# A change to a kernel

A Trainium2 kernel in raw Bass. Each change is traced through the code before it is run; then its result is given, and at the end why.

## The inputs

From the reference program:

~~~python
D_MODEL = 1024
BATCH = 1
SEQ = 512
DEPTH = 1
EPS = 1e-6
CONV_CH = 512
CONV_K = 31
N_HEADS = 8
HEAD_DIM = 64
ATT_W = N_HEADS * HEAD_DIM
N_IDX_HEADS = 4
IDX_DIM = 64
TOPK_MAX = 256
Q_BLOCK = 128
NUM_BUCKETS = 32
MAX_DISTANCE = 128
SSM_HEADS = 8
SSM_HEAD_DIM = 64
SSM_INNER = SSM_HEADS * SSM_HEAD_DIM
SSM_GROUPS = 2
SSM_STATE = 128
SSM_CONV_K = 4
SSM_XBC = SSM_INNER + 2 * SSM_GROUPS * SSM_STATE
CHUNK = 128
D_MIX = CONV_CH + ATT_W + SSM_INNER
COL_SIZES = [CONV_CH, CONV_CH,
             ATT_W, ATT_W, ATT_W,
             N_IDX_HEADS * IDX_DIM, IDX_DIM, N_IDX_HEADS,
             SSM_INNER, SSM_XBC, SSM_HEADS]
SPLITS = [int(v) for v in np.cumsum(COL_SIZES)[:-1]]
D_IN = int(sum(COL_SIZES))
D_FF = 2816
FFN_CONV_K = 3
kernel_name = "hybrid_conv_dsa_ssd_block"
_drawn_inputs = setup_inputs
def setup_inputs(seed: int = 0) -> dict:
    key = jax.random.key(seed)
    ks = jax.random.split(key, 24)
    f32 = jnp.float32
    nrm = lambda k, shape, scale: jax.random.normal(k, shape, f32) * scale
    gain = lambda k, shape: 1.0 + 0.05 * jax.random.normal(k, shape, f32)
    dt0 = jnp.exp(jax.random.uniform(ks[14], (DEPTH, SSM_HEADS), f32, math.log(1e-3), math.log(1e-1)))
    return {
        "x": jax.random.normal(ks[0], (BATCH, SEQ, D_MODEL), f32),
        "rel_bias": nrm(ks[1], (NUM_BUCKETS, N_HEADS), 0.1),
        "norm_mix_g": gain(ks[2], (DEPTH, D_MODEL)),
        "w_in": nrm(ks[3], (DEPTH, D_MODEL, D_IN), D_MODEL ** -0.5),
        "conv_dw_w": nrm(ks[4], (DEPTH, CONV_K, CONV_CH), CONV_K ** -0.5),
        "conv_dw_b": nrm(ks[5], (DEPTH, CONV_CH), 0.02),
        "conv_ln_g": gain(ks[6], (DEPTH, CONV_CH)),
        "conv_ln_b": nrm(ks[7], (DEPTH, CONV_CH), 0.02),
        "q_norm_g": gain(ks[8], (DEPTH, HEAD_DIM)),
        "k_norm_g": gain(ks[9], (DEPTH, HEAD_DIM)),
        "ssm_conv_w": nrm(ks[10], (DEPTH, SSM_CONV_K, SSM_XBC), SSM_CONV_K ** -0.5),
        "ssm_conv_b": nrm(ks[11], (DEPTH, SSM_XBC), 0.02),
        "dt_bias": dt0 + jnp.log(-jnp.expm1(-dt0)),
        "a_log": jnp.log(jax.random.uniform(ks[12], (DEPTH, SSM_HEADS), f32, 1.0, 16.0)),
        "d_skip": gain(ks[13], (DEPTH, SSM_HEADS)),
        "ssm_norm_g": gain(ks[15], (DEPTH, SSM_INNER)),
        "w_out": nrm(ks[16], (DEPTH, D_MIX, D_MODEL), D_MIX ** -0.5),
        "norm_ffn_g": gain(ks[17], (DEPTH, D_MODEL)),
        "w_up": nrm(ks[18], (DEPTH, D_MODEL, 2 * D_FF), D_MODEL ** -0.5),
        "ffn_conv_w": nrm(ks[19], (DEPTH, FFN_CONV_K, 2 * D_FF), FFN_CONV_K ** -0.5),
        "ffn_conv_b": nrm(ks[20], (DEPTH, 2 * D_FF), 0.02),
        "w_down": nrm(ks[21], (DEPTH, D_FF, D_MODEL), D_FF ** -0.5),
    }
def setup_inputs(seed=0):
    import zlib
    import numpy as np
    out = dict(_drawn_inputs(seed))
    spreads = {}
    factors = {'rel_bias': 7.377,
     'conv_dw_b': 4.379,
     'conv_ln_g': 2.891,
     'conv_ln_b': 8.0,
     'q_norm_g': 8.0,
     'k_norm_g': 8.0,
     'ssm_conv_b': 3.871,
     'd_skip': 4.747,
     'ffn_conv_b': 4.471}
    for name, (base, spread) in spreads.items():
        noise = np.random.default_rng([zlib.crc32(name.encode()), seed]).standard_normal(out[name].shape)
        drawn = base * np.exp(spread * noise) if base else spread * noise
        out[name] = __import__('jax').numpy.asarray(drawn.astype(out[name].dtype))
    for name, factor in factors.items():
        out[name] = (out[name] * factor).astype(out[name].dtype)
    return out
~~~

## The kernel

This version passes the check below. Parts that the changes do not touch are left out, as marked.

~~~python
from contextlib import ExitStack
import numpy as np
import concourse.bass as bass
from concourse import mybir
ALU = mybir.AluOpType
ACT = mybir.ActivationFunctionType
AX_X = mybir.AxisListType.X
F32 = mybir.dt.float32
F32R = mybir.dt.float32r
BF16 = mybir.dt.bfloat16
P = 128
SEQ, DM = 512, 1024
NT = SEQ // P
KD = DM // P
EPS = 1e-6
CONV_CH, CONV_K = 512, 31
NH, HD = 8, 64
NPAIR = NH // 2
NIH, ID = 4, 64
TOPK = 128
NBUCKET, MAXDIST = 32, 128
SH, SP_, SG, SK = 8, 64, 2, 4
D_FF, FK = 2816, 3
NF = D_FF // P
COLS = np.cumsum([0, CONV_CH, CONV_CH, 512, 512, 512, NIH * ID, ID, NIH, 512, 1024, SH])
C_CA, C_CG, C_Q, C_K, C_V, C_IQ, C_IK, C_IW, C_Z, C_XBC, C_DT = [int(v) for v in COLS[:-1]]
MASKED = -3.0e38
TAKEN = -3.3e38
NG = 640
R_CB, R_LG, R_LB, R_SW, R_SB, R_FB = 0, 4, 8, 12, 44, 52
R_QG, R_KG = 96, 97
R_SG = 98
N_ROW0 = 102
R_CW = N_ROW0
R_FW = R_CW + CONV_K * 4
N_PRM = R_FW + FK * 2 * NF
MIX_TILE = {"att": 4, "conv": 0, "ssm": 8}
CHUNKS = [("conv", 0), ("iq", 0), ("conv", 1)]
# ... lines 39 to 46 left out
ND = 2 * NP2
NRAW, NHI, NPART, AHEAD = 4, 3, 5, 4
NSLOT = 2
PE_MASK = LOGIT = SEGACT = True
UNIT_AT = [0, 1, 2, 3, 4, 6, 7, 9, 11, 13, 15, 17, 19, 21, 23, 25]
BF_CONSTS = 3
def bucket_onehot():
    n = np.maximum(np.arange(NG) - (P - 1), 0)
    nf = np.maximum(n, 1).astype(np.float32)
    half = NBUCKET // 2
    large = half + (np.log(nf / np.float32(half)) / np.float32(np.log(MAXDIST / half))
                    * np.float32(NBUCKET - half)).astype(np.int32)
    b = np.where(n < half, n, np.minimum(large, NBUCKET - 1))
    return (np.arange(NBUCKET)[:, None] == b[None, :]).astype(np.float32)
FILL = {6: "aa", 7: "aaa", 8: "aaa", 10: "1121", 11: "1212", 12: "31213", 14: "2131",
# ... lines 62 to 67 left out
POOL_SLOTS = {1: {15: 1, 16: 2, 21: 2, 22: 1, 23: 2, 24: 2, 29: 2, 30: 2, 31: 1, 32: 2, 33: 2,
                  34: 1, 35: 2, 36: 1, 37: 2, 38: 2, 39: 1, 40: 2, 41: 1},
              2: {43: 1, 44: 2, 45: 1, 46: 2, 47: 2, 48: 1, 49: 2, 50: 1, 51: 2, 52: 2, 53: 1,
                  54: 2, 55: 1, 56: 2, 57: 2, 58: 1, 59: 2, 60: 2, 61: 1, 62: 1}}
LN_SLOTS = (66, 66, 67, 67)
LNT_SLOTS = (69, 69, 70, 70)
CLO_SLOTS = (70, 70, 71, 71)
LATE_LO = CHUNKS.index(("out", ("att", 1)))
SSD_SLOTS = (68, 72, 76, 80)
DW_POOL = (1, 2)
POOL_COLS = 640
POOL_LO = []
def turn_banks(b):
    return 1 if 2 * P * (b + 1) <= 512 else 2
def make_plan():
    slots = [[("mg", n // 4, n % 4)] for n in range(4 * UP0)]
    front = [[] for _ in slots]
    def put(n, *steps):
        slots[n] += steps
    fill = [[] for _ in slots]
# ... lines 88 to 94 left out
    def spread(steps, a, b):
        for i, st_ in enumerate(steps):
            fill[a + i * (b - a + 1) // len(steps)].append(st_)
    at = {c: 4 * n for n, c in enumerate(CHUNKS[:UP0])}
# ... lines 99 to 176 left out
        (g, half), t = CHUNKS[c // 4][1], c % 4
        put(c + 1, ("wo", g, half, t))
    last = 4 * UP0 - 1
# ... lines 180 to 189 left out
PLAN = [("sqx", 0), ("norm", 0), ("sqx", 1), ("sqx", 2), ("norm", 1), ("sqx", 3), ("norm", 2),
        ("norm", 3), ("hTev", 0), ("hTev", 1), ("hi", 0), ("hTev", 2), ("hTev", 3), ("hTlo", 0),
        ("hTlo", 1), ("hTlo", 2), ("hTlo", 3), ("lo", 0), ("wsplit",)] + make_plan()
HT_LAST = ("hT", NT - 1, 1)
# ... lines 194 to 196 left out
    def group(*key):
        nonlocal n
        acc.append(key)
        n += 1
        step[key] = n
# ... lines 202 to 275 left out
HIGH = []
# ... lines 277 to 284 left out
FFN_BANK = [(len(ACC) + i) % 4 for i in range(4)]
ROUND0 = [(len(ACC) + i) // 4 for i in range(4)]
RING = {}
for ring, groups, first, count in (("acc", ACC, 0, 4), ("aux", AUX, 4, 3), ("out", OUT, 7, 1)):
    for n, g in enumerate(groups):
        RING[g] = (ring, n, first + n % count, n // count)
PAIR_BANK = [(7, 4), (5, 6), tuple(FFN_BANK[0:2]), tuple(FFN_BANK[2:4])]
FIRST = (("m6", 1, 0), ("m2", 0, 2), ("m4", 2, 3), ("m1", 3, 1))
SECOND = (("m5", 2, 0), ("m3", 0, 2), ("m7", 1, 1))
DRAINS = [(len(ACC) + 3 - b) // 4 for b in range(4)]
DRAINS += [sum(RING[g][2] == b for g in AUX) for b in (4, 5, 6)] + [len(OUT)]
def build(nc, x, rel_bias, norm_mix_g, w_in, conv_dw_w, conv_dw_b, conv_ln_g, conv_ln_b, q_norm_g,
          k_norm_g, ssm_conv_w, ssm_conv_b, dt_bias, a_log, d_skip, ssm_norm_g, w_out, norm_ffn_g,
          w_up, ffn_conv_w, ffn_conv_b, w_down, onehot, out):
    x, out = x[0], out[0]
    w_in, w_out, w_up, w_down = w_in[0], w_out[0], w_up[0], w_down[0]
    gdram = nc.dram_tensor("distance_table", (NH, NG), F32, kind="Internal").ap()
    wsums = nc.dram_tensor("weight_sums", (NP2 * P, 2560), F32, kind="Internal").ap()
    with ExitStack() as ctx:
        base = (nc.sbuf_base + 63) // 64 * 64
        top = [base]
        def at(name, shape, dt, offset=None):
            size = (int(np.prod(shape[1:])) * (2 if dt == BF16 else 4) + 31) // 32 * 32
            if offset is None:
                offset = top[0]
                top[0] += size
            return nc.alloc_sbuf_tensor_at(name, shape, dt, offset=offset)
        def region(kb):
            o = top[0]
            top[0] += int(kb * 1024)
            return o
        K = 1024
# ... lines 317 to 324 left out
        ones = at("ones", [P, P], F32)
        prm = at("prm", [P, N_PRM], F32)
        st = at("stats", [P, 832], F32)
        wraw = at("w_raw", [P, NSLOT, 2048], F32)
        whi = at("w_hi", [P, NSLOT, 2048], F32R)
        wlo = at("w_lo", [P, NSLOT, 2048], F32R)
        h0 = top[0]
        hhi = at("h_hi", [P, KD, SEQ], F32R)
        hlo = at("h_lo", [P, KD, SEQ], F32R)
        r2 = region(16)
        mix0 = top[0]
        r1, r3, r4, r5, r6, r7, rs = (region(kb) for kb in (16, 16, 16, 10.5, 16, 16, 8))
        x_sb = at("x_in", [P, NT, DM], F32, r2)
        xn = at("x_normed", [P, NT, DM], F32, r6)
        rows = at("param_rows", [P, 4, P], F32, rs)
        gm_row = at("gm_row", [P, DM], F32, r3)
        ws_raw = at("small_raw", [P, KD, ID + 12], F32, r4)
        ws_hi = at("small_hi", [P, KD, ID + 12], F32R, r4 + 4608)
        ws_lo = at("small_lo", [P, KD, ID + 12], F32R, r4 + 9216)
        oneh = at("onehot_sb", [NBUCKET, NG], F32, r5)
        relb = at("relb", [NBUCKET, NH], F32, r5 + 2560)
        gsb = at("gsb", [NH, NG], F32, r5 + 3 * K)
        tbias = at("tbias", [P, NH, 512], F32, r2)
        iqT = at("iqT", [P, 2, SEQ], F32, r3)
        ikT = at("ikT", [P, SEQ], F32, r3 + 4 * K)
        iwT = at("iwdtT", [P, SEQ], F32, rs + 2 * K)
# ... lines 351 to 407 left out
        MIX = {"att": (att_hi, att_lo), "conv": (conv_hi, conv_lo), "ssm": (ssm_hi, ssm_lo)}
        free = [0]
        def col(n):
            free[0] += n
            return st[:, free[0] - n:free[0]]
# ... lines 413 to 432 left out
        bank = [ctx.enter_context(nc.psum_tensor(f"bank{b}", [P, 512], F32)) for b in range(8)]
        def sem(name):
            return ctx.enter_context(nc.semaphore(name))
        s_x = [sem(f"x_landed{t}") for t in range(NT)]
        s_const, s_rows, s_small, s_hbc, s_oneh = (
            sem(n) for n in ("consts_made", "rows_landed", "small_landed",
                             "head_params_landed", "onehot_landed"))
        s_gout, s_trev, s_x2, s_yout, s_gm, s_gf = (
            sem(n) for n in ("gtable_stored", "trev_landed", "x2_landed", "y_stored",
                             "gm_row_landed", "gf_row_landed"))
        w_landed = [sem(f"w_landed{n}") for n in range(NSLOT)]
        w_hi_ready, w_lo_ready = sem("w_hi_ready"), sem("w_lo_ready")
        pool_lo_ready = sem("pool_lo_ready")
        ws_hi_ready, ws_lo_ready = sem("ws_hi_ready"), sem("ws_lo_ready")
        acc_step, aux_done, out_done = sem("acc_step"), sem("aux_done"), sem("out_done")
        drained = [sem(f"drained{b}") for b in range(8)]
        dve_step, act_step, pool_step = sem("dve_step"), sem("act_step"), sem("pool_step")
        hi_evac = sem("hi_evac")
        ssq_ready, ms_ready, rstd_ready = sem("ssq_ready"), sem("ms_ready"), sem("rstd_ready")
        xn_ready = sem("xn_ready")
        glu_ready = sem("glu_ready")
        top_step = {b: sem(f"top_step{b}") for b in (1, 2, 3)}
# ... lines 455 to 487 left out
        def ps(*key):
            return bank[RING[key][2]]
        def finished(eng, *key):
            ring, n = RING[key][:2]
            if ring in ("acc", "out"):
                eng.wait_ge(acc_step if ring == "acc" else out_done, STEP[key])
            else:
                eng.wait_ge(aux_done, n + 1)
        def evacuated(eng, *key):
            eng.wait_ge(drained[RING[key][2]], RING[key][3] + 1)
        def drain(ins, *key):
            ins.then_inc(drained[RING[key][2]], 1)
        def claim(eng, *key):
            if RING[key][3]:
                eng.wait_ge(drained[RING[key][2]], RING[key][3])
        def tap(eng, j, i):
            c = R_CW + 4 * (CONV_K - 1 - i) + j
# ... lines 505 to 511 left out
                eng.wait_ge(dw_taps[j], i)
                eng.scalar_tensor_tensor(
                    out=u_acc[:, j, i:], in0=u_in[:, j, 0:SEQ - i], scalar=w,
                    in1=u_acc[:, j, i:], op0=ALU.mult, op1=ALU.add).then_inc(dw_taps[j], 1)
        def parts_of(p):
            a = part4[:, :, :] if p % NPART == NPART - 1 else part[:, p % NPART, :, :]
            return a[:, 0, :], a[:, 1, :]
        def width(p):
            return 2048 if p < NP2 else 1536
        def part_lo(eng, c, ready):
            cols = slice(0, POOL_COLS) if ready is pool_lo_ready else \
                slice(POOL_COLS if c in POOL_LO else 0, 2048)
            eng.wait_ge(w_hi_ready, c + 1)
            slot = c % NSLOT
            eng.tensor_tensor(wlo[:, slot, cols], wraw[:, slot, cols],
                              whi[:, slot, cols].bitcast(F32), ALU.subtract).then_inc(ready, 1)
        @block.sync
        def _(sp):
            def load(c):
# ... lines 531 to 534 left out
                        sp.wait_ge(pool_lo_ready, POOL_LO.index(c - NSLOT) + 1)
                slot = wraw[:, c % NSLOT, :]
                done = w_landed[c % NSLOT]
                if what in ("iq", "xbc", "z"):
                    c0 = {"iq": C_IQ, "xbc": C_XBC, "z": C_Z}[what] + 256 * i
                    src = w_in[:, c0:c0 + 256].rearrange("(k p) n -> p k n", p=P)
                    dst = slot.rearrange("p (k n) -> p k n", k=KD)
                    for a in (0, 4):
                        sp.dma_start(dst[:, a:a + 4], src[:, a:a + 4]).then_inc(done, 16)
                elif what in ("conv", "up"):
                    w, ca, cg = (w_in, C_CA, C_CG) if what == "conv" else (w_up, 0, D_FF)
                    dst = slot.rearrange("p (k s n) -> p k s n", k=KD, s=2)
                    for s, c0 in enumerate((cg, ca)):
                        src = w[:, c0 + P * i:c0 + P * i + P].rearrange("(k p) n -> p k n", p=P)
                        sp.dma_start(dst[:, :, s], src).then_inc(done, 16)
                else:
                    if what == "out":
                        src = w_out[P * MIX_TILE[i[0]]:P * (MIX_TILE[i[0]] + 4),
                                    512 * i[1]:512 * i[1] + 512]
# ... lines 554 to 558 left out
                    for a in (0, 2):
                        sp.dma_start(dst[:, a:a + 2], src[:, a:a + 2]).then_inc(done, 16)
            def put_rows(r, v):
                sp.dma_start(rows[r % P:r % P + v.shape[0], r // P, :], v).then_inc(s_rows, 16)
            def vec(v):
                return v.rearrange("o (r c) -> (o r) c", c=P)
# ... lines 565 to 573 left out
            for w, v in enumerate((dt_bias, a_log, d_skip)):
                sp.dma_start(hbc[:, w, :], v.to_broadcast([P, SH])).then_inc(s_hbc, 16)
            put_rows(R_CB, vec(conv_dw_b))
            put_rows(R_LG, vec(conv_ln_g))
# ... lines 578 to 590 left out
            for s in PLAN:
                if s[0] == "lo" and s[1] + NSLOT < UP0 + 2:
                    load(s[1] + NSLOT)
                elif s[0] == "gtab":
# ... lines 595 to 600 left out
                    sp.wait_ge(xn_ready, NT)
                    sp.dma_start(tbias[:, :, :], src).then_inc(s_trev, 16)
                elif s == ("xt", 0):
                    for e in range(2):
# ... lines 605 to 607 left out
                elif s == ("seg", 2):
                    sp.wait_ge(xd_ready, 6 * 2)
                    sp.dma_start(gf_row[:, :], norm_ffn_g.to_broadcast([P, DM])).then_inc(s_gf, 16)
            blocks = draw[1]
            def load_blocks(j):
                sp.dma_start(blocks[:, 0:1024], w_down[bass.ds(j * P, P), :]).then_inc(s_stage, 16)
                sp.dma_start(blocks[:, 1024:2048], w_down[bass.ds(j * P + NP2 * P, P), :])\
                    .then_inc(s_stage, 16)
            def store_sums(j):
                sp.wait_ge(w_sum_ready, j * 5 + 5)
                sp.dma_start(wsums[bass.ds(j * P, P), 0:1024], w_sum[:, :]).then_inc(s_sums, 16)
                sp.dma_start(wsums[bass.ds(j * P, P), 1024:2560], blocks[:, 0:1536])\
                    .then_inc(s_sums, 16)
            def load_up(n, s):
                c = UP0 + 2 + s
                sp.wait_ge(w_lo_ready, n * 2 + (c - NSLOT + 1))
                dst = wraw[:, c % NSLOT, :].rearrange("p (k s n) -> p k s n", k=KD, s=2)
                for v, c0 in enumerate((D_FF, 0)):
                    src = w_up[:, bass.ds(n * P + (c0 + P * (1 + NP2 * s)), P)]
                    sp.dma_start(dst[:, :, v], src.rearrange("(k p) n -> p k n", p=P))\
                        .then_inc(w_landed[c % NSLOT], 16)
            load_up(0, 0)
            sp.wait_ge(acc_step, STEP[("wo", "conv", 1, NT - 1)])
# ... lines 631 to 640 left out
            def load_down(p):
# ... lines 642 to 652 left out
                if p < NP2:
                    sp.dma_start(dst[:, 0:512], w_down[r0:r0 + P, 0:512]).then_inc(done, 16)
                    sp.dma_start(dst[:, 512:2048], wsums[r0:r0 + P, 0:1536]).then_inc(done, 16)
                else:
                    sp.dma_start(dst[:, 0:1024], wsums[r0:r0 + P, 1536:2560]).then_inc(done, 16)
                    sp.dma_start(dst[:, 1024:1536], w_down[r1_:r1_ + P, 512:1024]).then_inc(done, 16)
            def store(t, half):
                f = slice(512 * half, 512 * half + 512)
                sp.dma_start(out[P * t:P * t + P, f], x2[:, t, f]).then_inc(s_yout, 16)
# ... lines 662 to 674 left out
                store(t, half)
            sp.wait_ge(s_yout, 16 * 2 * NT)
        @block.gpsimd
        def _(pool):
            n_link = [0]
            def link(ins):
                n_link[0] += 1
                ins.then_inc(pool_step, 1)
                pool.wait_ge(pool_step, n_link[0])
            link(pool.memset(ident[:, :], 0.0))
            link(pool.affine_select(out=ident[:, :], in_=ident[:, :], compare_op=ALU.not_equal,
                                    fill=1.0, base=0, pattern=[[-1, P]], channel_multiplier=1))
            link(pool.memset(half_neg, -0.5))
            link(pool.memset(ones[:, :], 1.0))
            link(pool.affine_select(out=tri[:, :], in_=ones[:, :], compare_op=ALU.is_ge, fill=0.0,
                                    base=0, pattern=[[1, P]], channel_multiplier=-1))
            link(pool.memset(neg_l[:, :], 0.0))
            link(pool.affine_select(out=neg_q[:, :], in_=neg_l[:, :], compare_op=ALU.is_ge,
                                    fill=MASKED, base=0, pattern=[[-1, P]], channel_multiplier=1))
            link(pool.affine_select(out=neg_l[:, :], in_=neg_l[:, :], compare_op=ALU.is_ge,
                                    fill=MASKED, base=0, pattern=[[1, P]], channel_multiplier=-1))
            pool.sem_inc(s_const, 1)
            def inverse_root(out_, in_, ready):
                n = out_.free_size()
                pool.tensor_tensor(out_, in_, half_neg[:, 0:n], ALU.pow).then_inc(ready, 1)
# ... lines 700 to 737 left out
                    def per_head(ap):
                        return ap.unsqueeze(2).to_broadcast([P, SH, SP_])
# ... lines 740 to 764 left out
        def _(act):
            n_link = [0]
            def link(ins):
                n_link[0] += 1
                ins.then_inc(act_step, 1)
                act.wait_ge(act_step, n_link[0])
            def high(out_, in_):
                act.activation(out_, in_, ACT.Copy).then_inc(hi_evac, 1)
            def take(dst, *key):
                finished(act, *key)
                drain(act.activation(dst, ps(*key)[:, :], ACT.Copy), *key)
            def split_hi(c):
                act.wait_ge(w_landed[c % NSLOT], 32 * (c // NSLOT + 1))
                if c >= NSLOT:
                    act.wait_ge(acc_step, STEP[("chunk", c - NSLOT)])
                act.activation(whi[:, c % NSLOT, :], wraw[:, c % NSLOT, :], ACT.Copy)\
                    .then_inc(w_hi_ready, 1)
            act.dma_start(gm_row[:, :], norm_mix_g.to_broadcast([P, DM])).then_inc(s_gm, 16)
            act.wait_ge(s_const, 1)
            act.activation(warm[:, 0:1], half_neg[:, 0:1], ACT.Square)
            def norm_hi(dst, key, t):
                for g in range(2):
                    finished(act, key, t, g)
                    high(dst[:, 4 * g:4 * g + 4, P * t:P * t + P],
                         ps(key, t, g)[:, :].rearrange("p (k q) -> p k q", k=4))
            for s in PLAN:
                k = s[0]
# ... lines 792 to 807 left out
                elif k == "wsplit":
                    act.wait_ge(s_small, 48)
                    act.activation(ws_hi[:, :, :], ws_raw[:, :, :], ACT.Copy).then_inc(ws_hi_ready, 1)
                elif k == "ev":
                    _, what, i = s
# ... lines 813 to 833 left out
                elif s == ("dt", 0):
                    act.wait_ge(nx_ready, 1)
                    act.activation(dte, dte, ACT.Exp).then_inc(dte_ready, 1)
                    act.wait_ge(s_hbc, 48)
                    act.activation(aneg, hbc[:, 1, :], ACT.Exp).then_inc(dte_ready, 1)
                elif s == ("dt", 1):
                    act.wait_ge(dtu_ready, 1)
                    act.activation(dtl, dtu, ACT.Ln).then_inc(dtl_ready, 1)
                elif k == "hi":
                    split_hi(s[1])
                elif k == "idx":
                    _, b, h = s
                    i = (b - 1) * NIH + h
                    W = P * (b + 1)
                    finished(act, *s)
                    if i >= 2:
                        act.wait_ge(relu_used, i - 1)
                    act.activation(relu[:, i % 2, 0:W], ps(*s)[:, 0:W], ACT.Relu,
                                   scale=ID ** -0.5 * NIH ** -0.5)\
                        .then_inc(drained[RING[s][2]], 1)
                elif k == "qkev":
                    _, what, t = s
# ... lines 856 to 861 left out
                    act.activation(sqs[:, i % 2, :], ps(what, t)[:, :], ACT.Square)\
                        .then_inc(drained[RING[(what, t)][2]], 1)
                elif k == "qkT":
                    dst, g = (qT, R_QG) if s[1] == "q" else (kT, R_KG)
# ... lines 866 to 888 left out
                elif k == "share":
                    u = s[1]
                    W = P * (u // NPAIR + 1)
# ... lines 892 to 896 left out
                elif k == "evT":
                    _, u, b, e = s
                    W = P * (b + 1)
# ... lines 900 to 979 left out
                elif k == "lnT":
# ... lines 981 to 988 left out
                    act.activation(conv_hi[:, j, :].rearrange("p (t q) -> p t q", t=NT), v,
                                   ACT.Copy).then_inc(chi_ready, 1)
            act.wait_ge(s_const, 1)
            act.activation(warm[:, 1:2], half_neg[:, 0:1], ACT.Silu)
            def up_two(n, pair=False, last=False):
                for s in range(2):
                    c = UP0 + s + 1
                    if last and s == 1:
                        act.wait_ge(d_landed[0], 32)
                    else:
                        act.wait_ge(w_landed[c % NSLOT], n * 32 + 32 * (c // NSLOT + 1))
                    act.wait_ge(acc_step, n * 4 + (STEP0 + 2 * s))
                    act.activation(whi[:, c % NSLOT, :], wraw[:, c % NSLOT, :], ACT.Copy)\
                        .then_inc(w_hi_ready, 1)
                    act.wait_ge(gg_ready, n * 2 + (s + 1))
                    for v in range(2):
# ... lines 1005 to 1019 left out
                    if pair and s == 0:
# ... lines 1021 to 1025 left out
                        act.activation(hi[:, :, 768:1024], g_raw[:, bass.ds(n + (NP2 - 1), 1), 256:512],
                                       ACT.Copy).then_inc(ghi_ready, 1)
            def down_hi(p):
                act.wait_ge(d_landed[p % NRAW], 32 * (p // NRAW + 1))
                if p == 2:
                    act.wait_ge(acc_step, STEP0 + 2 * NF)
                else:
                    act.wait_ge(pair_done, p - NHI + 1)
                act.activation(dhi[p % NHI][:, 0:width(p)], draw[p % NRAW][:, 0:width(p)], ACT.Copy)\
                    .then_inc(w_hi_ready, 1)
            def parts_hi(p):
                act.wait_ge(g_sum_ready, 2 * p + 2)
                if p == AHEAD:
                    act.wait_ge(acc_step, STEP0 + 2 * NF)
                else:
                    act.wait_ge(pair_done, p - NPART + 1)
                hi, sums = parts_of(p)[0], gsum[p % 2]
                n = 768 if p < NP2 else 512
                act.activation(hi[:, 0:n], sums[:, 0:n], ACT.Copy).then_inc(ghi_ready, 1)
                plain = g_raw[:, p + NP2, 256:512] if p < NP2 else g_raw[:, p - NP2, 0:256]
                act.activation(hi[:, n:n + 256], plain, ACT.Copy).then_inc(ghi_ready, 1)
            up_two(0)
            with act.Fori(1, AHEAD + 1) as n:
# ... lines 1049 to 1052 left out
            act.activation(dhi[1][:, 1024:2048], draw[1][:, 1024:2048], ACT.Copy)\
                .then_inc(w_hi_ready, 1)
            for p in range(2, ND):
                down_hi(p)
                if AHEAD <= p + 2 < ND:
                    parts_hi(p + 2)
                if p == NP2 + 1:
                    for n, b in enumerate(PAIR_BANK[1] + PAIR_BANK[2]):
                        act.wait_ge(m_done, 2 + n + 1)
                        act.activation(kept[:, n, :], bank[b][:, :], ACT.Copy).then_inc(m_kept, 1)
        @block.vector
        def _(dve):
            n_link = [0]
            def link(ins):
                n_link[0] += 1
                ins.then_inc(dve_step, 1)
                dve.wait_ge(dve_step, n_link[0])
            def wait_high(key):
                dve.wait_ge(hi_evac, HIGH.index(key) + 1)
            def norm_lo(key, t):
                for g in range(2):
                    dve.wait_ge(hi_evac, HIGH.index((key, t, g)) + 1)
                    c = (slice(None), slice(4 * g, 4 * g + 4), slice(P * t, P * t + P))
                    drain(dve.tensor_tensor(hlo[c], ps(key, t, g)[:, :]
                                            .rearrange("p (k q) -> p k q", k=4),
                                            hhi[c].bitcast(F32), ALU.subtract), key, t, g)
            for s in PLAN:
                k = s[0]
                if k == "sqx":
                    t = s[1]
                    c = ssq[:, t:t + 1]
                    dve.wait_ge(ssq_ready, t + 1)
                    dve.tensor_scalar(c, c, 1.0 / DM, EPS, ALU.mult, ALU.add).then_inc(ms_ready, 1)
                elif k == "norm":
                    t = s[1]
                    if t == 0:
                        dve.wait_ge(s_gm, 16)
                    dve.wait_ge(rstd_ready, t + 1)
                    dve.scalar_tensor_tensor(out=xn[:, t, :], in0=x_sb[:, t, :],
                                             scalar=rstd[:, t:t + 1], in1=gm_row[:, :],
                                             op0=ALU.mult, op1=ALU.mult).then_inc(xn_ready, 1)
                elif k == "hTlo":
                    norm_lo("hT", s[1])
                elif k == "wsplit":
                    dve.tensor_scalar(ident_b[:, :], ident[:, :], 1.0, None, ALU.mult)\
                        .then_inc(bf_ready, 1)
                    dve.tensor_scalar(neg_qb[:, :], neg_q[:, :], 1.0, None, ALU.mult)\
                        .then_inc(bf_ready, 1)
                    dve.tensor_scalar(neg_lb[:, :], neg_l[:, :], 1.0, None, ALU.mult)\
                        .then_inc(bf_ready, 1)
                    dve.wait_ge(ws_hi_ready, 1)
# ... lines 1104 to 1130 left out
                    link(dve.scalar_tensor_tensor(out=dtv, in0=dtx, scalar=0.0, in1=dtv,
                                                  op0=ALU.max, op1=ALU.add))
                    dve.wait_ge(dte_ready, 2)
                    dve.scalar_tensor_tensor(
                        out=dta.rearrange("p (t h) -> p t h", h=SH),
                        in0=dtv.rearrange("p (t h) -> p t h", h=SH), scalar=-1.0,
                        in1=aneg.unsqueeze(1).to_broadcast([P, NT, SH]), op0=ALU.mult,
                        op1=ALU.mult).then_inc(dta_ready, 1)
                elif k == "lo":
                    part_lo(dve, s[1], w_lo_ready)
                elif k == "glu":
                    j = s[1]
                    evacuated(dve, "ca", j)
                    evacuated(dve, "cg", j)
                    dve.scalar_tensor_tensor(out=u_in[:, j, :], in0=u_acc[:, j, :], scalar=1.0,
                                             in1=u_in[:, j, :], op0=ALU.add, op1=ALU.mult)\
                        .then_inc(glu_ready, 1)
                elif k == "dw" and s[1] not in DW_POOL:
                    tap(dve, *s[1:])
                elif k == "idx":
                    _, b, h = s
                    i = (b - 1) * NIH + h
                    W = P * (b + 1)
# ... lines 1154 to 1176 left out
                elif k == "sel":
                    b = s[1]
                    W = P * (b + 1)
# ... lines 1180 to 1196 left out
                elif k == "qkn":
# ... lines 1198 to 1202 left out
                    dve.tensor_tensor(v3, v3, rqk[:, NH * i:NH * i + NH].unsqueeze(2)
                                      .to_broadcast([P, NH, HD]), ALU.mult).then_inc(qkn_ready, 1)
                elif k == "logit":
                    _, u, b, hp = s
                    W = P * (b + 1)
# ... lines 1208 to 1396 left out
            def weight_sums(j):
                b11, b12, b21, b22 = (draw[1][:, 512 * k:512 * k + 512] for k in range(4))
                dve.wait_ge(s_stage, j * 32 + 32)
                dve.tensor_tensor(w_sum[:, 0:512], b11, b12, ALU.add).then_inc(w_sum_ready, 1)
                dve.tensor_tensor(w_sum[:, 512:1024], b11, b21, ALU.subtract)\
                    .then_inc(w_sum_ready, 1)
                dve.tensor_tensor(b11, b11, b22, ALU.add).then_inc(w_sum_ready, 1)
                dve.tensor_tensor(b12, b12, b22, ALU.subtract).then_inc(w_sum_ready, 1)
                dve.tensor_tensor(b21, b21, b22, ALU.add).then_inc(w_sum_ready, 1)
            def up_two(n, pair=False, last=False):
                for s in range(2):
                    c = UP0 + s + 1
                    dve.wait_ge(w_hi_ready, n * 2 + (c + 1))
                    dve.tensor_tensor(wlo[:, c % NSLOT, :], wraw[:, c % NSLOT, :],
                                      whi[:, c % NSLOT, :].bitcast(F32), ALU.subtract)\
# ... lines 1412 to 1443 left out
                    if last and s == 1:
                        dve.wait_ge(w1_hi_ready, 1)
                        dve.tensor_tensor(dlo[1][:, 0:1024], draw[1][:, 0:1024],
                                          dhi[1][:, 0:1024].bitcast(F32), ALU.subtract)\
                            .then_inc(w1_lo_ready, 1)
                        dve.wait_ge(w_hi_ready, DN0 + 2)
                        dve.tensor_tensor(dlo[1][:, 1024:2048], draw[1][:, 1024:2048],
                                          dhi[1][:, 1024:2048].bitcast(F32), ALU.subtract)\
# ... lines 1452 to 1467 left out
            def down_lo(p):
                dve.wait_ge(w_hi_ready, DN0 + p + 1)
                f = slice(0, width(p))
                dve.tensor_tensor(dlo[p % NHI][:, f], draw[p % NRAW][:, f],
                                  dhi[p % NHI][:, f].bitcast(F32), ALU.subtract)\
                    .then_inc(w_lo_ready, 1)
# ... lines 1474 to 1492 left out
            def parts_lo(p):
                dve.wait_ge(ghi_ready, 2 * p + 2)
                hi, lo = parts_of(p)
                n = 768 if p < NP2 else 512
                dve.tensor_tensor(lo[:, 0:n], gsum[p % 2][:, 0:n], hi[:, 0:n].bitcast(F32),
                                  ALU.subtract).then_inc(glo_ready, 1)
                plain = g_raw[:, p + NP2, 256:512] if p < NP2 else g_raw[:, p - NP2, 0:256]
                dve.tensor_tensor(lo[:, n:n + 256], plain, hi[:, n:n + 256].bitcast(F32),
                                  ALU.subtract).then_inc(glo_ready, 1)
            added, n_added = {}, [0]
            def add_to(t, half, term, op):
                if (t, half) in added:
                    dve.wait_ge(x_added, added[(t, half)])
                n_added[0] += 1
                added[(t, half)] = n_added[0]
                c = x2[:, t, 512 * half:512 * half + 512]
                dve.tensor_tensor(c, c, term, op).then_inc(x_added, 1)
# ... lines 1510 to 1561 left out
        def _(pe):
            def product(o, terms, first=True, last=True):
                n = len(terms)
                for i, (whi_, wlo_, mhi, mlo) in enumerate(terms):
                    for q, (a, b) in enumerate(((whi_, mhi), (whi_, mlo), (wlo_, mhi))):
                        ins = pe.matmul(o, a, b, start=first and i == 0 and q == 0,
                                        stop=last and i == n - 1 and q == 2)
                return ins
            def turn(o, in_):
                n = in_.shape[0]
                return pe.transpose(o, in_, ident[0:n, 0:n])
            def channels(c, v, o, ks, f=slice(0, SEQ)):
                h, l = (w[:, c % NSLOT, :].rearrange("p (k s n) -> p k s n", k=KD, s=2)
                        for w in (whi, wlo))
                return product(o, [(h[:, kk, v], l[:, kk, v], hhi[:, kk, f], hlo[:, kk, f])
                                   for kk in ks], first=ks[0] == 0, last=ks[-1] == KD - 1)
            def first_pass(w, h, first, last, f=slice(0, SEQ)):
                w = w[:, 0, :].rearrange("p (k s n) -> p k s n", k=KD, s=2)
                for v in range(2):
                    for kk in range(KD):
                        ins = pe.matmul(ps("cg" if v == 0 else "ca", 0)[:, f], w[:, kk, v], h[:, kk, f],
                                        start=first and kk == 0, stop=last and kk == KD - 1)
                    if last:
                        ins.then_inc(acc_step, 1)
            def turn_norm(src, key, t):
                for g in range(2):
                    if key == "h2T":
                        pe.wait_ge(x2n_ready if g else x2s_ready, t + 1)
                    claim(pe, key, t, g)
                    for kk in range(4):
                        ins = turn(ps(key, t, g)[:, P * kk:P * kk + P],
                                   src[:, t, P * (4 * g + kk):P * (4 * g + kk) + P])
                    ring = RING[(key, t, g)][0]
                    ins.then_inc({"acc": acc_step, "aux": aux_done, "out": out_done}[ring], 1)
            for s in PLAN:
                k = s[0]
                if k == "norm":
                    if s[1] == 0:
                        pe.wait_ge(s_const, 1)
                    pe.wait_ge(xn_ready, s[1] + 1)
                    turn_norm(xn, "hT", s[1])
                elif k == "h2":
                    turn_norm(x2n, "h2T", s[1])
                elif k == "up0":
                    _, part, v = s
                    for t in (2 * part, 2 * part + 1):
                        for g in range(2):
                            evacuated(pe, "h2T", t, g)
# ... lines 1610 to 1625 left out
                elif k == "small":
                    pe.wait_ge(ws_lo_ready, 1)
                    claim(pe, "ik", 0)
                    product(ps("ik", 0)[0:ID + 12, :],
                            [(ws_hi[:, kk, :], ws_lo[:, kk, :], hhi[:, kk, :], hlo[:, kk, :])
                             for kk in range(KD)]).then_inc(aux_done, 1)
                elif k == "iwT":
                    evacuated(pe, "ik", 0)
# ... lines 1634 to 1639 left out
                elif k == "gtab":
                    pe.wait_ge(s_oneh, 32)
                    for i in range(2):
                        claim(pe, "gt", i)
                        n = 512 if i == 0 else NG - 512
                        pe.matmul(ps("gt", i)[0:NH, 0:n], relb[:, :], oneh[:, 512 * i:512 * i + n],
                                  start=True, stop=True).then_inc(aux_done, 1)
                elif k == "mg":
                    _, c, q = s
                    what, i = CHUNKS[c]
                    if c == 0:
                        if q == 0:
                            pe.wait_ge(w_hi_ready, 1)
                            claim(pe, "cg", 0)
                            claim(pe, "ca", 0)
                            for half in range(2):
                                pe.wait_ge(hi_evac, HIGH.index(("hT", 2 * half + 1, 1)) + 1)
                                first_pass(whi, hhi, half == 0, False,
                                           slice(256 * half, 256 * half + 256))
                        elif q == 1:
                            for t in range(NT):
                                for g in range(2):
                                    evacuated(pe, "hT", t, g)
                            first_pass(whi, hlo, False, False)
                        elif q == 2:
                            pe.wait_ge(w_lo_ready, 1)
                            if c in POOL_LO:
                                pe.wait_ge(pool_lo_ready, 1)
                            first_pass(wlo, hhi, False, True)
                        continue
                    if q == 0:
                        pe.wait_ge(w_lo_ready, c + 1)
                        if c in POOL_LO:
# ... lines 1673 to 1710 left out
                elif k == "idx":
# ... lines 1712 to 1716 left out
                    pe.matmul(ps(*s)[:, 0:P * (b + 1)], iqT[r, h // 2, P * b:P * b + P],
                              ikT[r, 0:P * (b + 1)], start=True, stop=True).then_inc(aux_done, 1)
                elif k == "qkT":
                    tok = q_tok if s[1] == "q" else k_tok
# ... lines 1721 to 1725 left out
                elif k == "score":
# ... lines 1727 to 1729 left out
                    W = P * (b + 1)
# ... lines 1731 to 1739 left out
                    for e in range(2):
                        r = slice(HD * e, HD * e + HD)
                        pe.matmul(ps("score", u, e)[:, 0:W], qT[r, hp, P * b:P * b + P],
                                  kT[r, hp, 0:W], start=False, stop=True).then_inc(aux_done, 1)
                elif k == "turn":
                    _, u, b, hp, bank_ = s
                    W = P * (b + 1)
# ... lines 1747 to 1871 left out
            for v in range(2):
                pe.wait_ge(drained[FFN_BANK[2 + v]], ROUND0[2 + v])
                channels(UP0 + 1, v, bank[FFN_BANK[2 + v]][:, :], range(KD)).then_inc(acc_step, 1)
            with pe.Fori(0, NF // 2 - 1) as n:
                for s in range(2):
                    c = UP0 + s
                    pe.wait_ge(w_lo_ready, n * 2 + (c + 3))
                    for v in range(2):
                        i = 2 * s + v
                        pe.wait_ge(drained[FFN_BANK[i]], n + (ROUND0[i] + 1))
                        channels(c, v, bank[FFN_BANK[i]][:, :], range(KD)).then_inc(acc_step, 1)
            def part_product(p, m, w_col, g_col, t, first, last):
                g_hi, g_lo = parts_of(p)
                q = slice(256 * g_col + P * t, 256 * g_col + P * t + P)
                f = slice(512 * w_col, 512 * w_col + 512)
                return product(bank[PAIR_BANK[m][t]][:, :],
                               [(g_hi[:, q], g_lo[:, q], dhi[p % NHI][:, f], dlo[p % NHI][:, f])],
                               first=first, last=last)
            def pair_ready(p):
                if p == 1:
                    pe.wait_ge(w1_lo_ready, 1)
                else:
                    pe.wait_ge(w_lo_ready, DN0 + p + 1)
                pe.wait_ge(glo_ready, 2 * p + 3)
# ... lines 1896 to 1930 left out
_INS = ["x", "rel_bias", "norm_mix_g", "w_in", "conv_dw_w", "conv_dw_b", "conv_ln_g", "conv_ln_b",
        "q_norm_g", "k_norm_g", "ssm_conv_w", "ssm_conv_b", "dt_bias", "a_log", "d_skip",
        "ssm_norm_g", "w_out", "norm_ffn_g", "w_up", "ffn_conv_w", "ffn_conv_b", "w_down"]
def kernel(**inputs):
    import concourse.bacc as bacc
    from concourse.bass_utils import run_bass_kernel_spmd
    nc = bacc.Bacc("TRN2", target_bir_lowering=False, num_devices=1)
    arrays = {f"in_{n}": np.ascontiguousarray(inputs[n]) for n in _INS}
    arrays["in_onehot"] = bucket_onehot()
    args = [nc.dram_tensor(n, a.shape, mybir.dt.from_np(a.dtype), kind="ExternalInput").ap()
            for n, a in arrays.items()]
    out = nc.dram_tensor("out_x", (1, SEQ, DM), F32, kind="ExternalOutput").ap()
    build(nc, *args, out)
    r = run_bass_kernel_spmd(nc, [arrays], core_ids=[0])
    return r.results[0]["out_x"]
~~~

## The check

Each version is built for the chip and then run in the instruction-level simulator with its race detector on. The run must end, and the outputs must be finite and agree with the reference within bounds. A version can fail by a data race, a semaphore race, a deadlock, NaN or inf, wrong values, a read of memory that it has not written, or a refusal by the build. The simulator fills memory that was never written with NaN and refuses most reads of bytes that still belong to an earlier tile.

## Change 1, to the kernel above

~~~diff
--- before.py
+++ after.py
@@ -75,6 +75,7 @@
 LATE_LO = CHUNKS.index(("out", ("att", 1)))
 SSD_SLOTS = (68, 72, 76, 80)
 DW_POOL = (1, 2)
+WARM = (4, 10)
 POOL_COLS = 640
 POOL_LO = []
 def turn_banks(b):
@@ -293,6 +294,7 @@
 SECOND = (("m5", 2, 0), ("m3", 0, 2), ("m7", 1, 1))
 DRAINS = [(len(ACC) + 3 - b) // 4 for b in range(4)]
 DRAINS += [sum(RING[g][2] == b for g in AUX) for b in (4, 5, 6)] + [len(OUT)]
+GM_BANKS = [RING["hT", NT - 1, 0][2], RING["hT", NT - 2, 1][2]]
 def build(nc, x, rel_bias, norm_mix_g, w_in, conv_dw_w, conv_dw_b, conv_ln_g, conv_ln_b, q_norm_g,
           k_norm_g, ssm_conv_w, ssm_conv_b, dt_bias, a_log, d_skip, ssm_norm_g, w_out, norm_ffn_g,
           w_up, ffn_conv_w, ffn_conv_b, w_down, onehot, out):
@@ -338,6 +340,7 @@
         xn = at("x_normed", [P, NT, DM], F32, r6)
         rows = at("param_rows", [P, 4, P], F32, rs)
         gm_row = at("gm_row", [P, DM], F32, r3)
+        gm_line = at("gm_line", [1, DM], F32, r3 + 4 * DM)
         ws_raw = at("small_raw", [P, KD, ID + 12], F32, r4)
         ws_hi = at("small_hi", [P, KD, ID + 12], F32R, r4 + 4608)
         ws_lo = at("small_lo", [P, KD, ID + 12], F32R, r4 + 9216)
@@ -442,6 +445,8 @@
                              "gm_row_landed", "gf_row_landed"))
         w_landed = [sem(f"w_landed{n}") for n in range(NSLOT)]
         w_hi_ready, w_lo_ready = sem("w_hi_ready"), sem("w_lo_ready")
+        gate_landed, value_hi_ready = sem("first_gate_landed"), sem("first_value_hi_ready")
+        ones_made, gm_spread, gm_row_ready = sem("ones_made"), sem("gm_spread"), sem("gm_row_ready")
         pool_lo_ready = sem("pool_lo_ready")
         ws_hi_ready, ws_lo_ready = sem("ws_hi_ready"), sem("ws_lo_ready")
         acc_step, aux_done, out_done = sem("acc_step"), sem("aux_done"), sem("out_done")
@@ -518,6 +523,8 @@
             return a[:, 0, :], a[:, 1, :]
         def width(p):
             return 2048 if p < NP2 else 1536
+        def first_part(w, s):
+            return w[:, 0, :].rearrange("p (k s n) -> p k s n", k=KD, s=2)[:, :, s]
         def part_lo(eng, c, ready):
             cols = slice(0, POOL_COLS) if ready is pool_lo_ready else \
                 slice(POOL_COLS if c in POOL_LO else 0, 2048)
@@ -541,6 +548,13 @@
                     dst = slot.rearrange("p (k n) -> p k n", k=KD)
                     for a in (0, 4):
                         sp.dma_start(dst[:, a:a + 4], src[:, a:a + 4]).then_inc(done, 16)
+                elif c == 0:
+                    dst = slot.rearrange("p (k s n) -> p k s n", k=KD, s=2)
+                    src = w_in[:, C_CG:C_CG + P].rearrange("(k p) n -> p k n", p=P)
+                    sp.dma_start(dst[:, :, 0], src).then_inc(gate_landed, 16)
+                    src = w_in[:, C_CA:C_CA + P].rearrange("(k p) n -> p k n", p=P)
+                    for a in (0, 4):
+                        sp.dma_start(dst[:, a:a + 4, 1], src[:, a:a + 4]).then_inc(done, 16)
                 elif what in ("conv", "up"):
                     w, ca, cg = (w_in, C_CA, C_CG) if what == "conv" else (w_up, 0, D_FF)
                     dst = slot.rearrange("p (k s n) -> p k s n", k=KD, s=2)
@@ -681,11 +695,12 @@
                 n_link[0] += 1
                 ins.then_inc(pool_step, 1)
                 pool.wait_ge(pool_step, n_link[0])
+            link(pool.memset(ones[:, :], 1.0))
+            pool.sem_inc(ones_made, 1)
             link(pool.memset(ident[:, :], 0.0))
             link(pool.affine_select(out=ident[:, :], in_=ident[:, :], compare_op=ALU.not_equal,
                                     fill=1.0, base=0, pattern=[[-1, P]], channel_multiplier=1))
             link(pool.memset(half_neg, -0.5))
-            link(pool.memset(ones[:, :], 1.0))
             link(pool.affine_select(out=tri[:, :], in_=ones[:, :], compare_op=ALU.is_ge, fill=0.0,
                                     base=0, pattern=[[1, P]], channel_multiplier=-1))
             link(pool.memset(neg_l[:, :], 0.0))
@@ -779,7 +794,7 @@
                     act.wait_ge(acc_step, STEP[("chunk", c - NSLOT)])
                 act.activation(whi[:, c % NSLOT, :], wraw[:, c % NSLOT, :], ACT.Copy)\
                     .then_inc(w_hi_ready, 1)
-            act.dma_start(gm_row[:, :], norm_mix_g.to_broadcast([P, DM])).then_inc(s_gm, 16)
+            act.dma_start(gm_line[:, :], norm_mix_g).then_inc(s_gm, 16)
             act.wait_ge(s_const, 1)
             act.activation(warm[:, 0:1], half_neg[:, 0:1], ACT.Square)
             def norm_hi(dst, key, t):
@@ -840,7 +855,12 @@
                     act.wait_ge(dtu_ready, 1)
                     act.activation(dtl, dtu, ACT.Ln).then_inc(dtl_ready, 1)
                 elif k == "hi":
-                    split_hi(s[1])
+                    if s[1] == 0:
+                        act.wait_ge(gate_landed, 16)
+                        act.activation(first_part(whi, 0), first_part(wraw, 0), ACT.Copy)\
+                            .then_inc(w_hi_ready, 1)
+                    else:
+                        split_hi(s[1])
                 elif k == "idx":
                     _, b, h = s
                     i = (b - 1) * NIH + h
@@ -1076,6 +1096,10 @@
                     drain(dve.tensor_tensor(hlo[c], ps(key, t, g)[:, :]
                                             .rearrange("p (k q) -> p k q", k=4),
                                             hhi[c].bitcast(F32), ALU.subtract), key, t, g)
+            for g in range(2):
+                dve.wait_ge(gm_spread, g + 1)
+                dve.tensor_copy(gm_row[:, 512 * g:512 * g + 512], bank[GM_BANKS[g]][:, :])\
+                    .then_inc(gm_row_ready, 1)
             for s in PLAN:
                 k = s[0]
                 if k == "sqx":
@@ -1086,11 +1110,14 @@
                 elif k == "norm":
                     t = s[1]
                     if t == 0:
-                        dve.wait_ge(s_gm, 16)
+                        dve.wait_ge(gm_row_ready, 2)
                     dve.wait_ge(rstd_ready, t + 1)
                     dve.scalar_tensor_tensor(out=xn[:, t, :], in0=x_sb[:, t, :],
                                              scalar=rstd[:, t:t + 1], in1=gm_row[:, :],
                                              op0=ALU.mult, op1=ALU.mult).then_inc(xn_ready, 1)
+                elif s == ("hi", 0):
+                    dve.wait_ge(w_landed[0], 32)
+                    dve.tensor_copy(first_part(whi, 1), first_part(wraw, 1)).then_inc(value_hi_ready, 1)
                 elif k == "hTlo":
                     norm_lo("hT", s[1])
                 elif k == "wsplit":
@@ -1137,6 +1164,8 @@
                         in1=aneg.unsqueeze(1).to_broadcast([P, NT, SH]), op0=ALU.mult,
                         op1=ALU.mult).then_inc(dta_ready, 1)
                 elif k == "lo":
+                    if s[1] == 0:
+                        dve.wait_ge(value_hi_ready, 1)
                     part_lo(dve, s[1], w_lo_ready)
                 elif k == "glu":
                     j = s[1]
@@ -1575,9 +1604,9 @@
                         for w in (whi, wlo))
                 return product(o, [(h[:, kk, v], l[:, kk, v], hhi[:, kk, f], hlo[:, kk, f])
                                    for kk in ks], first=ks[0] == 0, last=ks[-1] == KD - 1)
-            def first_pass(w, h, first, last, f=slice(0, SEQ)):
+            def first_pass(w, h, first, last, f=slice(0, SEQ), parts=(0, 1)):
                 w = w[:, 0, :].rearrange("p (k s n) -> p k s n", k=KD, s=2)
-                for v in range(2):
+                for v in parts:
                     for kk in range(KD):
                         ins = pe.matmul(ps("cg" if v == 0 else "ca", 0)[:, f], w[:, kk, v], h[:, kk, f],
                                         start=first and kk == 0, stop=last and kk == KD - 1)
@@ -1597,6 +1626,19 @@
                 k = s[0]
                 if k == "norm":
                     if s[1] == 0:
+                        def idle_product():
+                            pe.matmul(bank[RING[HT_LAST][2]][:, 0:P], ones[:, :], ones[:, :],
+                                      start=True, stop=True)
+                        pe.wait_ge(ones_made, 1)
+                        for _ in range(WARM[0]):
+                            idle_product()
+                        pe.wait_ge(s_gm, 16)
+                        for g in range(2):
+                            pe.matmul(bank[GM_BANKS[g]][:, :], ones[0:1, :],
+                                      gm_line[0:1, 512 * g:512 * g + 512],
+                                      start=True, stop=True).then_inc(gm_spread, 1)
+                        for _ in range(WARM[1]):
+                            idle_product()
                         pe.wait_ge(s_const, 1)
                     pe.wait_ge(xn_ready, s[1] + 1)
                     turn_norm(xn, "hT", s[1])
@@ -1653,14 +1695,19 @@
                             claim(pe, "cg", 0)
                             claim(pe, "ca", 0)
                             for half in range(2):
+                                f = slice(256 * half, 256 * half + 256)
                                 pe.wait_ge(hi_evac, HIGH.index(("hT", 2 * half + 1, 1)) + 1)
-                                first_pass(whi, hhi, half == 0, False,
+                                first_pass(whi, hhi, half == 0, False, f, parts=(0,))
+                                if half == 0:
+                                    pe.wait_ge(value_hi_ready, 1)
+                                first_pass(whi, hhi, half == 0, False, f, parts=(1,))
+                        elif q == 1:
+                            for half in range(2):
+                                for t in (2 * half, 2 * half + 1):
+                                    for g in range(2):
+                                        evacuated(pe, "hT", t, g)
+                                first_pass(whi, hlo, False, False,
                                            slice(256 * half, 256 * half + 256))
-                        elif q == 1:
-                            for t in range(NT):
-                                for g in range(2):
-                                    evacuated(pe, "hT", t, g)
-                            first_pass(whi, hlo, False, False)
                         elif q == 2:
                             pe.wait_ge(w_lo_ready, 1)
                             if c in POOL_LO:
~~~

### Trace

**Step 1. The hunks in order.**
- `WARM = (4, 10)`: counts of filler matmuls.
- `GM_BANKS`: the banks of `("hT",3,0)` and `("hT",2,1)`.
- `gm_line` [1, 1024] F32 at `r3 + 4096`.
- Five new semaphores: `gate_landed`, `value_hi_ready`, `ones_made`, `gm_spread`, `gm_row_ready`.
- `first_part(w, s)`: the s half of slot 0, shape [P, 8, 128].
- `load(0)`: the gate counts on `gate_landed`; the value comes in two DMAs on `w_landed[0]`.
- Pool: the `ones` memset moves first, then `ones_made`.
- ACT: the gain DMA fills only `gm_line`; `("hi", 0)` copies only the gate half.
- DVE: two copies PSUM → `gm_row`; `norm` 0 waits on them; a new `("hi", 0)` branch copies the value half; `lo` 0 waits on it.
- PE: filler and gain-spreading matmuls before the first transposes; `first_pass` takes `parts`; q 0 and q 1 are re-split.

**Step 2. Load counts.** Do the thresholds still hold on `w_landed[0]`? The gate adds 16 to `gate_landed`, and ACT waits 16. The value adds 2 × 16 = 32 to `w_landed[0]`, and DVE waits 32. Chunk 2 on the same slot waits `32 * (2 // 2 + 1)` = 64, which is the old 32 plus 32, so the total is unchanged. Can chunk 2's increments meet the wait for 32? `load(2)` is issued at `("lo", 0)`; its waits are partly left out. The `lo` on DVE comes after DVE's own wait for 32, so the ordering holds wherever that load waits for the `lo`. The old loop enumerated `(cg, ca)`, so s = 0 is the gate and s = 1 the value, and the new destinations `dst[:, :, 0]` and `dst[:, a:a + 4, 1]` match. Both sides of the value DMAs are [128, 4, 128].

**Step 3. `whi` slot 0 now has two writers.** ACT writes 128-element runs at s = 0 and DVE those at s = 1, so the bytes are disjoint. Readers: `part_lo(dve, 0)` waits `value_hi_ready` 1 and `w_hi_ready` 1, covering both halves of `whi` and, through ACT's wait on `gate_landed`, the gate bytes of `wraw`. On PE, q 0 waits `w_hi_ready` 1 before parts (0,), then `value_hi_ready` 1 before parts (1,) in half 0. Half 1, q 1 and q 2 follow on the same queue. ACT's `split_hi(2)` overwrites the slot after `acc_step` reaches `STEP[("chunk", 0)]`. PE passes that only after `w_lo_ready` 1, so both DVE accesses are done.

Would Pool's `part_lo` read chunk 0 without `value_hi_ready`? Only if 0 is in `POOL_LO`; it starts empty. The printed lines establish no such use.

**Step 4. Types.** `tensor_copy` F32 → F32R on DVE in SBUF has matching shapes. DVE already writes F32R tiles by `tensor_tensor` into `hlo` and `wlo`, so the output type is one that it produces. The low part is computed from the actual `whi` bits, so the split stays consistent with what was stored.

**Step 5. Who writes `gm_line`, and is its place free?** `gm_row` takes 4096 bytes at r3, so `gm_line` covers r3 + 4096 to r3 + 8192, inside the 16 KiB region. `ikT` at `r3 + 4 * K` shares those bytes. Its contents come from PE's `ik` product, issued after the spread matmuls that read `gm_line`. Matmuls complete in program order, so a wait on that later product covers the earlier reads. Other r3 aliases are left out. The input `norm_mix_g` is [1, 1024], equal to the destination; the DMA adds 16 and PE waits `s_gm` 16.

**Step 6. `ones`.** Pool's `link` waits for the memset's completion, then `pool.sem_inc(ones_made, 1)`. PE waits 1 before the first filler. `tri` still reads `ones` after a linked memset. The number of linked operations is unchanged.

**Step 7. The spread.** `ones[0:1, :]` as stationary [1, 128] and `gm_line[0:1, 512g : 512g + 512]` as moving give [128, 512], one full bank: each row is 1.0 × gain. `start=True` clears old bits. DVE copy 0 waits `gm_spread` 1, copy 1 waits 2. The single incrementing engine finishes in order, so the counts name the right matmul. `norm` 0 waits `gm_row_ready` 2, and DVE's own completion semaphore covers its read-after-write. Later norms follow.

**Step 8. PSUM collisions.** Is bank g = 0 being read by DVE while PE writes something else there? PE goes on with spread 1, then ten fillers into `HT_LAST`'s bank, columns 0:128. This is safe if the three banks differ. `HT_LAST` is `("hT",3,1)`; the others are the two preceding groups. The group lists are left out, so the bank numbers cannot be formed; adjacent members of a ring of 3 or 4 get different banks by `first + n % count`, and different rings have disjoint banks. The out ring has only bank 7, so only two of these groups both placed there would coincide; no printed line shows that.

The first transposes wait `xn_ready` 1. That comes from `norm` 0 after both copies, so they cannot overtake DVE's reads.

**Step 9. Stale filler sums.** The fillers leave 128.0 and set bits under the later transposes. Would those add? The same turn helper also serves `h2T`, whose banks earlier products have already filled with set bits, so these transposes must overwrite.

**Step 10. Accumulation in chunk 0.** Half 0 starts `cg`, then `ca`; half 1 has `start=False` on columns whose bits are clear, so it overwrites. That is the old order per bank. In q 1, half 0 waits for tokens 0 and 1 to be evacuated before reading `hlo[..., 0:256]`; half 1 waits for tokens 2 and 3. Each column receives its eight terms once. q 2 still stops the groups and increments `acc_step` twice: `parts` defaults to (0, 1).

**Step 11. Deadlock.** DVE waits first on `gm_spread`; PE needs only Pool's memset and ACT's DMA, neither of which needs DVE. DVE's `("hi", 0)` needs a load with no predecessor. ACT's gate copy needs only its DMA. PE's wait on `value_hi_ready` has a DVE producer placed before the `hTlo` steps, and that producer needs nothing from chunk 0's matmuls. No cycle appears.

**Step 12. Forecast.** Every new read has a counted producer. The riskiest access is DVE's copy out of `GM_BANKS` beside the PE fillers. It is closed against the transposes by `dve.wait_ge(gm_row_ready, 2)` ahead of `xn_ready`, and against the fillers by the ring's bank formula, with the group lists unseen. The smaller risks are hidden r3 aliases and `POOL_LO`. A pass is expected.

Verdict before the run: it passes the check (chance of passing: 84 in 100).

### Result

The version passed the check. It also gave the right result on a Trainium2 chip.

## Why change 1 passed

A near version failed with a semaphore race:

~~~text
SemaphoreRace: DVE (I-1939) waits for semaphore $117 w_hi_ready >= 1, which can be met by DVE (I-1920) (incremented it to 1) and also by Activation (I-768) (incremented it to 2): on hardware the wait may pass after either.
~~~

From that version to this one:

~~~diff
--- before.py
+++ after.py
@@ -446,5 +446,5 @@
         w_landed = [sem(f"w_landed{n}") for n in range(NSLOT)]
         w_hi_ready, w_lo_ready = sem("w_hi_ready"), sem("w_lo_ready")
-        gate_landed, gate_hi_ready = sem("first_gate_landed"), sem("first_gate_hi_ready")
+        gate_landed, value_hi_ready = sem("first_gate_landed"), sem("first_value_hi_ready")
         ones_made, gm_spread, gm_row_ready = sem("ones_made"), sem("gm_spread"), sem("gm_row_ready")
         pool_lo_ready = sem("pool_lo_ready")
@@ -859,5 +859,5 @@
                         act.wait_ge(gate_landed, 16)
                         act.activation(first_part(whi, 0), first_part(wraw, 0), ACT.Copy)\
-                            .then_inc(gate_hi_ready, 1)
+                            .then_inc(w_hi_ready, 1)
                     else:
                         split_hi(s[1])
@@ -1118,5 +1118,5 @@
                 elif s == ("hi", 0):
                     dve.wait_ge(w_landed[0], 32)
-                    dve.tensor_copy(first_part(whi, 1), first_part(wraw, 1)).then_inc(w_hi_ready, 1)
+                    dve.tensor_copy(first_part(whi, 1), first_part(wraw, 1)).then_inc(value_hi_ready, 1)
                 elif k == "hTlo":
                     norm_lo("hT", s[1])
@@ -1166,5 +1166,5 @@
                 elif k == "lo":
                     if s[1] == 0:
-                        dve.wait_ge(gate_hi_ready, 1)
+                        dve.wait_ge(value_hi_ready, 1)
                     part_lo(dve, s[1], w_lo_ready)
                 elif k == "glu":
@@ -1692,5 +1692,5 @@
                     if c == 0:
                         if q == 0:
-                            pe.wait_ge(gate_hi_ready, 1)
+                            pe.wait_ge(w_hi_ready, 1)
                             claim(pe, "cg", 0)
                             claim(pe, "ca", 0)
@@ -1700,5 +1700,5 @@
                                 first_pass(whi, hhi, half == 0, False, f, parts=(0,))
                                 if half == 0:
-                                    pe.wait_ge(w_hi_ready, 1)
+                                    pe.wait_ge(value_hi_ready, 1)
                                 first_pass(whi, hhi, half == 0, False, f, parts=(1,))
                         elif q == 1:
~~~

The place most easily broken is `w_hi_ready`, a running count whose other chunk-split increments come from ACT. The change moves half of chunk 0's split to DVE. Here ACT's gate copy keeps the first increment, `.then_inc(w_hi_ready, 1)`, and DVE's value copy signals its own semaphore, `.then_inc(value_hi_ready, 1)`. Value 1 of `w_hi_ready` can then mean only that the gate half is done; `part_lo` for chunk 0 and PE wait on `value_hi_ready` separately.

The near version put the DVE copy on `w_hi_ready` and ACT's gate copy on `gate_hi_ready`. Nothing made ACT's next counted copy, `split_hi(1)`, wait for DVE. The message names the pair: DVE (I-1939) waits for 1, which DVE (I-1920) or Activation (I-768) can meet. The waiter is likely `eng.wait_ge(w_hi_ready, c + 1)` in `part_lo` with c = 0, and I-768 likely chunk 1's split.

The deciding rule, that a wait must not be satisfiable by a different unordered increment, comes from the message. This version also gave the right result on the chip.

The trace in hindsight. Step 3 came nearest to it: it pairs each half of `whi` with its own semaphore, "`value_hi_ready` 1 and `w_hi_ready` 1, covering both halves". It never asked whether another increment could meet those waits; step 2 asked that only of `w_landed[0]`. Steps 5 and 8 rested in part on left-out lines (the r3 aliases, the group lists), and step 9 inferred overwriting from the use of `h2T`. The pass shows no reported fault from those doubts in the simulator, and the chip gave the right result; the bank numbers themselves stay unprinted.

To carry over. When part of a step moves to another engine, check every wait on the running semaphore it used to increment: either each increment that a wait did not count is ordered after that wait or after the increments it counted, as when one engine keeps them all in order, or the moved part gets a semaphore of its own.
